# A change to a kernel

A Trainium2 kernel in raw Bass. Each change is traced through the code before it is run; then its result is given, and at the end why.

## The inputs

From the reference program:

~~~python
D_MODEL = 1024
BATCH = 1
SEQ = 1024
DEPTH = 1
DEC_BATCH = 8
DEC_SEQ = 1
PAST_LEN = 2048
PAGE_SIZE = 128
HEAD_DIM = 64
A_HEADS = 8
KV_HEADS = 2
GROUP = A_HEADS // KV_HEADS
CMP_STRIDE = 16
CMP_LEN = 2 * CMP_STRIDE
SEL_BLOCK = 64
N_SELECT = 16
WINDOW = 512
Q_BLOCK = 128
ATTN_SCALE = HEAD_DIM ** -0.5
B_HEADS = 8
B_DK = 128
B_DV = 64
HGRN_CHUNK = 32
D_FF = 4 * D_MODEL
DEEPNORM_ALPHA = (2.0 * DEPTH) ** 0.25
DEEPNORM_BETA = (8.0 * DEPTH) ** -0.25
LN_EPS = 1e-5
NEG = -1e30
FORCE = 1e6
Q_A = A_HEADS * HEAD_DIM
KV_A = 2 * KV_HEADS * HEAD_DIM
GATE_A = 3 * A_HEADS
Q_B = B_HEADS * B_DK
F_B = B_HEADS * B_DK
I_B = B_HEADS * B_DV
G_B = B_HEADS * B_DV
MERGE = 2 * D_MODEL
SPLITS = (Q_A, KV_A, KV_A, KV_A, GATE_A, Q_B, F_B, I_B, G_B, MERGE)
D_IN = Q_A + 3 * KV_A + GATE_A + Q_B + F_B + I_B + G_B + MERGE
kernel_name = 'nsa_hgrn2_deepnorm_hybrid_step'
~~~

The reference program's inputs, by name, type and shape:

~~~text
x_prompt: float32 [1, 1024, 1024]
x_sample: float32 [8, 1, 1024]
cache_cmp_kv: float32 [1, 160, 128, 2, 2, 64]
cache_sel_kv: float32 [1, 160, 128, 2, 2, 64]
cache_win_kv: float32 [1, 8, 512, 2, 2, 64]
state_hgrn: float32 [1, 8, 8, 128, 64]
page_table: int32 [8, 16]
w_in: float32 [1, 1024, 6424]
cmp_w: float32 [1, 2, 32, 64, 64]
cmp_pos: float32 [1, 2, 32, 64]
hgrn_lb_logits: float32 [2, 1024]
hgrn_norm_g: float32 [1, 64]
w_br_a: float32 [1, 512, 1024]
w_br_b: float32 [1, 512, 1024]
w_out: float32 [1, 1024, 1024]
ln1_g: float32 [1, 1024]
ln1_b: float32 [1, 1024]
w_up: float32 [1, 1024, 4096]
w_down: float32 [1, 4096, 1024]
ln2_g: float32 [1, 1024]
ln2_b: float32 [1, 1024]
~~~

## The kernel

This version passes the check below. Parts that the changes do not touch are left out, as marked.

~~~python
from contextlib import ExitStack
import numpy as np
import concourse.bass as bass
from concourse import mybir
F32 = mybir.dt.float32
F32R = mybir.dt.float32r
BF16 = mybir.dt.bfloat16
I32 = mybir.dt.int32
U32 = mybir.dt.uint32
ALU = mybir.AluOpType
ACT = mybir.ActivationFunctionType
AX = mybir.AxisListType
P = 128
D = 1024
KD = D // P
SEQ = 1024
NQ = SEQ // P
NB = 8
T = SEQ + NB
HD = 64
# ... lines 21 to 23 left out
STRIDE = 16
NCMP_P = SEQ // STRIDE
# ... lines 26 to 43 left out
CONSTS = {}
def constants():
# ... lines 46 to 73 left out
    at, out = 0, []
# ... lines 75 to 94 left out
class Steps:
    def __init__(self, eng, sem):
        self.eng, self.sem, self.n = eng, sem, 0
    def __call__(self, ins):
        ins.then_inc(self.sem, 1)
        self.n += 1
        self.eng.wait_ge(self.sem, self.n)
def hybrid_step(nc, x_p, x_s, c_cmp, c_sel, c_win, state, table, w_in, cmp_w, cmp_pos, lb_logits, norm_g,
                w_br_a, w_br_b, w_out, ln1_g, ln1_b, w_up, w_down, ln2_g, ln2_b, consts, kpos, dbias, before_d,
                y_p, y_s_out, cmp_p, sel_p, win_p, hg_p, cmp_s, sel_s, win_s, hg_s):
    with ExitStack() as ctx:
# ... lines 106 to 111 left out
        def const(name, rows=P):
            at, n = CONSTS[name]
            return K[0:rows, at:at + n]
        ident = const("ident")
        at, n = CONSTS["cmpmask"]
        masks = sb("masks", [P, at + n], BF16)
        def mask(name, i=0, n=P):
            at = CONSTS[name][0] + i * n
            return masks[:, at:at + n]
# ... lines 121 to 123 left out
        aT = sb("aT", [P, 4, T])
# ... lines 125 to 128 left out
        arena_at = (nc.sbuf_base + 31) // 32 * 32
        arena = sb("arena", [P, ARENA])
        PS = ctx.enter_context(nc.psum_tensor("PS", [P, 8, 512], F32))
        def rounded(name, base, at, *dims):
            assert base + 4 * (at + int(np.prod(dims))) <= arena_at + 4 * ARENA
            return nc.alloc_sbuf_tensor_at(name, [P, *dims], F32R, offset=base + 4 * at)
        def view(at, *dims, rows=P):
            n = int(np.prod(dims))
            assert at + n <= ARENA, (at, n)
            v = arena[0:rows, at:at + n]
            names = "abcd"[:len(dims)]
            if len(dims) > 1:
                v = v.rearrange(f"p ({' '.join(names)}) -> p {' '.join(names)}",
                                **{names[i]: dims[i] for i in range(1, len(dims))})
            return v
# ... lines 144 to 148 left out
        small = view(o, 64); o += 64
# ... lines 150 to 152 left out
        o_kept = o = (o + 7) // 8 * 8
        hA = view(o, 10, T); o += 10 * T
        kvtok = view(o, NQ, 768); o += NQ * 768
        o_kc = o; o += 2 * NCMP_P
        vcN = view(o, 2, HD, rows=NCMP_P); o += 2 * HD
        o_k = o; o += 4 * SEQ
        hG = view(o, T, rows=24)
        cmpT = view(o, 4, NCMP_P, rows=HD)
        cmpK = view(o + 256, 4, NCMP_P, rows=HD)
        posrow = arena[64:65, o:o + SEQ + 2 * NCMP_P]
        PT = [view(o, 2, 512)]
        o += SEQ + 2 * NCMP_P
# ... lines 165 to 171 stand in the diff
        xhA = rounded("x_high_att", arena_at, o_kvtok, KD, T)
        xl = rounded("x_low", xT_at, 0, KD, T)
        whA = rounded("w_high_att", arena_at, o_kvtok + KD * T, 2, KD, P)
# ... lines 175 to 185 stand in the diff
        xt_ps, xt_act, xt_dve = sem("xt_turned"), sem("xt_copied_act"), sem("xt_copied_dve")
        w_in_s = [sem(f"w_loaded{i}") for i in range(WR)]
        u_ps, u_act = sem("unit_chunk_ready"), sem("unit_chunk_copied")
        wh_act, wl_dve = sem("weight_high_parts"), sem("weight_low_parts")
        x_dve, x_pool = sem("x_whole_again_dve"), sem("x_whole_again_pool")
# ... lines 191 to 193 left out
        cp_ps, cp_act, cp_dve = sem("cmp_parts_ready"), sem("cmp_copied_act"), sem("cmp_steps_dve")
        kc_act, kc_dve = sem("compressed_k_high"), sem("compressed_k_low")
        ka_act, ka_dve, ka_pool, pos_in = sem("k_high_staged"), sem("k_low_staged"), sem("positions_staged"), sem("positions_loaded")
        q_s, ss_ps, e_act, m_dve, p_dve, q_row = (sem("q_staged"), sem("scores_ready"), sem("exp_done"), sem("max_done"),
                                      sem("probs_scaled"), sem("slope_row_set"))
        dch = sem("dve_steps")
        t_ps, t_act, t_dve, pv_ps, o_act = (sem("probs_turned"), sem("probs_copied_act"), sem("probs_copied_dve"),
# ... lines 201 to 203 left out
        wv = w_in[0].rearrange("(k p) c -> p k c", p=P)
        wv = (wv[:, 0:4], wv[:, 4:8])
        units = [(wv, C_QA + P * i, P, hA[:, i, :], ACT.Copy) for i in range(10)]
        units += [(wv, C_GLA, 24, hG, ACT.Sigmoid)]
        NU_ATT = len(units)
# ... lines 209 to 219 stand in the diff
                return [(0, P * b, P, P * b) for b in range(i + 1)]
            lo = max(0, i - 4)
            return [(1, P * b, P, P * (b - lo)) for b in range(lo, i + 1)] + [(2, 0, NCMP_P, 640)]
        def groups(j):
            bl = blocks(j)
            return [bl[:4]] + ([bl[4:]] if len(bl) > 4 else [])
        first_group = [0]
        second_groups = [0]
        for j in range(NJ):
            first_group.append(first_group[-1] + len(groups(j)))
            second_groups.append(second_groups[-1] + len(groups(j)) - 1)
        def evacuations(gr):
# ... lines 232 to 238 stand in the diff
        raww = view(o - 4096, NB, 4, P)
        ktd = view(o, 2, 512); o += 1024
        Prow = view(o, NSEL + NWIN + NCMP_S, rows=NROW)
        rk1 = view(o, NBLK_S, NBLK_S, rows=16)
        rk2 = view(o + NBLK_S * NBLK_S, NBLK_S, NBLK_S, rows=16)
# ... lines 244 to 264 left out
        before = view(o, NBLK_S, NBLK_S, rows=16)
        acc8 = view(o_kept + 4096, 2, P)
# ... lines 267 to 392 left out
        def _(sp):
# ... lines 394 to 401 left out
            sp.dma_start(posrow, kpos).then_inc(pos_in, 16)
# ... lines 403 to 412 left out
            for c in range(2):
                for part in range(2):
                    sp.dma_start(cw2[:, c, :, HD * part:HD * (part + 1)],
                                 cmp_w[0, c, STRIDE * part:STRIDE * (part + 1)].rearrange(
                                     "(q two) d e -> (two d) q e", two=2)).then_inc(cw_in, 16)
# ... lines 418 to 513 left out
        def split_product(pe, out, wh, wlow, xh, xlow):
            tiles = len(wh)
# ... lines 516 to 519 left out
        def split_high(act, n, dst):
            m = units[n][2]
            act.wait_ge(w_in_s[n % WR], 32 * (n // WR + 1))
            act.activation(dst[:, :, 0:m], wring[:, n % WR, :, 0:m], ACT.Copy).then_inc(wh_act, 1)
# ... lines 524 to 546 left out
        def _(pe):
# ... lines 548 to 564 left out
            for t in range(NQ + 1):
# ... lines 566 to 569 left out
                for j in range(6):
                    mm = pe.transpose(PS[0:n, bank + j // 4, P * (j % 4):P * (j % 4 + 1)],
                                      hA[:, 4 + j, P * t:P * t + n], ident)
                    if j == 3:
                        mm.then_inc(kt_ps, 1)
                pe.transpose(PS[0:n, bank + 1, 256:280], hG[0:24, P * t:P * t + n], ident[0:24, 0:24]).then_inc(kt_ps, 1)
            pe.wait_ge(cw_in, 16 * 16)
            pe.wait_ge(kt_dve, 3 * (NQ + 1))
            for c in range(2):
                for g in range(2):
                    for l in range(STRIDE):
                        mm = pe.matmul(PS[:, 4 + g, c * NCMP_P:(c + 1) * NCMP_P],
                                       cw64[HD * g:HD * (g + 1), c, l, :],
                                       hA[HD * g:HD * (g + 1), 4 + c, l:SEQ:STRIDE],
# ... lines 584 to 587 left out
                                   cpos[:, c, q:q + 1], start=(q == 0), stop=(q == 15))
            mm.then_inc(cp_ps, 1)
            pe.wait_ge(cp_dve, 3)
            for g in range(2):
                mm = pe.transpose(PS[0:NCMP_P, 3, HD * g:HD * (g + 1)], cmpK[:, 2 + g, :], ident[0:HD, 0:HD])
            mm.then_inc(cp_ps, 1)
# ... lines 594 to 611 stand in the diff
                g = h // 4
                if not wc:
                    spans = [(0, g, k0, min(512, P * (i + 1) - k0), k0) for k0 in range(0, P * (i + 1), 512)]
                else:
                    lo, n = P * max(0, i - 4), P * min(i + 1, 5)
                    spans = [(1, g, lo + k0, min(512, n - k0), k0) for k0 in range(0, n, 512)]
# ... lines 618 to 634 stand in the diff
                h, i, wc = job(j)
                if gi == 0:
                    pe.wait_ge(p_dve, j + 1)
                    if j >= 1:
                        pe.wait_ge(t_act, j)
                else:
                    if second_groups[j] >= 1:
                        pe.wait_ge(t_dve, second_groups[j])
# ... lines 643 to 668 stand in the diff
            for j in range(NJ + 1):
                if j + 2 < NJ:
                    scores(j + 2)
# ... lines 672 to 680 stand in the diff
            pe.matmul(PS[:, 7, 0:NB], const("pagespread", PAGES), tabf, start=True, stop=True).then_inc(pe_r, 1)
            pe.matmul(PS[0:NROW, 6, 0:24], const("ownT", NB), gates[0:NB, NQ, :], start=True, stop=True).then_inc(pe_r, 1)
            def cmp_turn(n):
                pe.wait_ge(raw_in[n % 2], 16 * (n // 2 + 1))
                for a, (c, par, q) in enumerate((c, par, q) for c in range(2) for par in range(2) for q in range(4)):
                    if a % 4 == 0 and n >= 1:
                        pe.wait_ge((cx_act, cx_dve)[c], 4 * (n - 1) + 2 * (par + 1))
                    at = 256 * (2 * q + par) + P * c
                    mm = pe.transpose(PS[:, a // 4, P * (a % 4):P * (a % 4 + 1)], raw[:, n % 2, at:at + P], ident)
# ... lines 690 to 704 left out
            for n in range(18):
# ... lines 706 to 709 left out
                if n >= 3 and n % 2:
                    b = (n - 3) // 2
                    pe.wait_ge(kv_d, b + 1)
                    pe.transpose(PS[:, 4 + 2 * (b % 2), 256:384], vct[:, b % 2, :], ident).then_inc(vc_ps, 1)
# ... lines 714 to 719 left out
            pe.matmul(PS[0:16, 1, 0:NCMP_S], const("gsum", NROW), P_cmp, start=True, stop=True).then_inc(pe_r, 1)
            pe.wait_ge(rank_s, 1)
            pe.matmul(PS[0:NROW, 6, 0:NBLK_S], const("gspread", 16), blkm[:, 3, :], start=True, stop=True).then_inc(pe_r, 1)
# ... lines 723 to 772 left out
            for b in range(NB):
                cols, r0 = slice(8 * b, 8 * b + 8), 32 * (b % 4)
# ... lines 775 to 817 left out
            for h in range(HG):
# ... lines 819 to 850 left out
                for t in range(NQ):
                    out = PS[:, bank, DV * t:DV * (t + 1)]
                    pe.matmul(out, atm[:, t, :], vt[:, t, DV * h:DV * (h + 1)], start=True, stop=False,
                              skip_group_check=True)
# ... lines 855 to 879 left out
            for s in range(NM):
                i, ci = s // 3, s % 3
                c0, cn = CHUNKS[ci]
# ... lines 883 to 886 left out
                for ab in range(2):
# ... lines 888 to 892 left out
                    split_product(pe, PS[:, 4 * (s % 2) + ab, 0:cn], [whM[:, 2 * (i % 2) + ab, k] for k in range(KD)],
                                  [wl[:, n % WR, k] for k in range(KD)], [xhM[:, k, c0:c0 + cn] for k in range(KD)],
                                  [xl[:, k, c0:c0 + cn] for k in range(KD)]).then_inc(g_ps, 1)
# ... lines 896 to 930 left out
            def up(i):
                n = U_U + i
                pe.wait_ge(wl_dve, SPLITS_U + i + 1)
                for ci, (c0, cn) in enumerate(CHUNKS):
# ... lines 935 to 937 left out
                    split_product(pe, unit_out(x, P, cn), [whM[:, i % 2, k] for k in range(KD)],
                                  [wl[:, n % WR, k] for k in range(KD)], [x1h[:, k, c0:c0 + cn] for k in range(KD)],
                                  [xl[:, k, c0:c0 + cn] for k in range(KD)]).then_inc(u_ps, 1)
            def down(g):
# ... lines 942 to 944 left out
                for t in range(NQ + 1):
                    tk = slice(P * t, P * t + toks(t))
                    for half in range(2):
                        d, cols = 18 * g + 2 * t + half, slice(512 * half, 512 * (half + 1))
                        if d >= 3:
                            pe.wait_ge(dn_dve, d - 2)
                        split_product(pe, PS[0:toks(t), 5 + d % 3, :], [u[:, j, 1, tk] for j in range(2)],
                                      [u[:, j, 0, tk] for j in range(2)], [wdh[:, j, cols] for j in range(2)],
                                      [w[:, j, cols] for j in range(2)]).then_inc(dn_ps, 1)
# ... lines 954 to 960 left out
        def _(act):
            act.wait_ge(c_in, 16)
            act.activation(masks[:, :], K[:, 0:masks.shape[1]], ACT.Copy).then_inc(mk_act, 1)
            for t in range(NQ + 1):
# ... lines 965 to 967 left out
                for half in range(2):
                    act.wait_ge(xt_ps, 2 * t + half + 1)
                    act.activation(xhA[:, 4 * half:4 * half + 4, P * t:P * t + n],
                                   PS[:, 2 * (t % 2) + half, :].rearrange("p (j n) -> p j n", j=4)[:, :, 0:n], ACT.Copy
                                   ).then_inc(xt_act, 1)
            def unit_copy(n):
                v, c, m, dst, fn = units[n]
                for ci, (c0, cn) in enumerate(CHUNKS):
                    act.wait_ge(u_ps, 3 * n + ci + 1)
                    act.activation(dst[0:m, c0:c0 + cn], unit_out(3 * n + ci, m, cn), fn).then_inc(u_act, 1)
            for n in range(NU_ATT):
                if 1 <= n < NU_ATT - 1:
# ... lines 980 to 1025 stand in the diff
            act.activation(kc1[0:HD, :, :], cmpK[:, 0:2, :], ACT.Copy).then_inc(kc_act, 1)
            exp(0)
# ... lines 1028 to 1049 stand in the diff
                act.wait_ge(dc_ps, 2 * b + 2)
                if b >= 1:
                    act.wait_ge(kv_d, b)
                act.activation(tmp1, PS[HD:P, 4 + 2 * (b % 2):6 + 2 * (b % 2), 0:256].rearrange(
                    "p c (g n) -> p c g n", g=2), ACT.Copy).then_inc(kv_a, 1)
            for n in range(16):
                for s in range(2):
# ... lines 1057 to 1059 left out
                    for g in range(2):
                        act.activation(xt_of(n, 0, s, g), PS[HD * g:HD * (g + 1), s, :].rearrange("p (q n) -> p q n", q=4),
                                       ACT.Copy).then_inc(cx_act, 1)
# ... lines 1063 to 1068 left out
            ast(act.activation(P_cmp, P_cmp, ACT.Exp, bias=dsm[:, 0:1], accum_out=dsm[:, 3:4]))
            act.wait_ge(vc_s, NB)
            for m in range(16):
                act.wait_ge(raw_in[m % 2], 16 * ((m + 16) // 2 + 1))
                act.activation(vall[:, m // 2, 8 * (m % 2):8 * (m % 2) + 8, :],
                               raw[:, m % 2, :].rearrange("p (l c) -> p l c", l=8)[:, :, P:2 * P], ACT.Copy).then_inc(v_s, 1)
# ... lines 1075 to 1077 left out
                act.activation(ktd[:, 0, :], PS[:, 4, :], ACT.Copy).then_inc(d_act, 1)
            for b in range(NB):
                act.wait_ge(d_ps, 96 + b + 1)
                act.wait_ge(sc_ps, (31, 32)[b] if b < 2 else 33 + b - 1)
                act.activation(ktd[:, b % 2, :], PS[:, 4 + b % 2, :], ACT.Copy).then_inc(d_act, 1)
# ... lines 1083 to 1090 left out
            act.activation(lbt[:, 3, :], lbt[:, 3, :], ACT.Exp).then_inc(lb_act, 1)
            act.activation(lbt[:, 4, :], lbt[:, 4, :], ACT.Exp).then_inc(lb_act, 1)
# ... lines 1093 to 1109 left out
            def decay(h):
# ... lines 1111 to 1115 left out
                act.activation(lfb, lcb, ACT.Exp, scale=-1.0).then_inc(he, 1)
                act.wait_ge(he, 2 * h + 1)
                act.activation(lcb, lcb, ACT.Exp).then_inc(he, 1)
# ... lines 1119 to 1140 left out
            act.activation(xhM[:, 0, :], xT[:, 0, :], ACT.Copy).then_inc(xh_act, 1)
            for ab in range(2):
                split_high(act, U_M + ab, whM[:, ab])
            for k in range(1, KD):
                act.activation(xhM[:, k, :], xT[:, k, :], ACT.Copy).then_inc(xh_act, 1)
# ... lines 1146 to 1175 left out
            for i in range(F_FF // P):
# ... lines 1177 to 1179 left out
                for ci, (c0, cn) in enumerate(CHUNKS):
                    act.wait_ge(u_ps, 3 * (U_U + i - (U_U - U_M)) + ci + 1)
                    act.activation(uT[g % 2][:, i % 2, 0, c0:c0 + cn], unit_out(3 * i + ci, P, cn), ACT.Relu).then_inc(relu_act, 1)
                act.wait_ge(sq_dve, i + 1)
                act.activation(uR[g % 2][:, i % 2, 1, :], uT[g % 2][:, i % 2, 0, :], ACT.Copy).then_inc(uh_act, 1)
                if i + 2 < F_FF // P:
                    split_high(act, U_U + i + 2, whM[:, i % 2])
                if i % 2 == 1:
# ... lines 1188 to 1190 left out
                    act.activation(wdh[:, :, :], wdn[:, g % 2], ACT.Copy).then_inc(wdh_act, 1)
            rn = Steps(act, l2_r)
            for t in range(NQ + 1):
# ... lines 1194 to 1198 left out
                act.activation(x1[0:n, t, :], x1[0:n, t, :], ACT.Identity, scale=rstd2[0:n, t, 1:2],
                               bias=rstd2[0:n, t, 2:3]).then_inc(l2_n, 1)
        @block.vector
        def _(dve):
            for t in range(NQ + 1):
# ... lines 1204 to 1206 left out
                for half in range(2):
                    dve.wait_ge(xt_act, 2 * t + half + 1)
                    s = (slice(None), slice(4 * half, 4 * half + 4), slice(P * t, P * t + n))
                    dve.tensor_tensor(xl[s], PS[:, 2 * (t % 2) + half, :].rearrange("p (j n) -> p j n", j=4)[:, :, 0:n],
                                      xhA[s].bitcast(F32), ALU.subtract).then_inc(xt_dve, 1)
# ... lines 1212 to 1214 left out
            for k in range(5):
                dve.tensor_tensor(xT[:, k, :], xl[:, k, :].bitcast(F32), xhA[:, k, :].bitcast(F32), ALU.add).then_inc(x_dve, 1)
# ... lines 1217 to 1226 left out
            def low_k(g):
                for br in range(2):
                    k = hA[HD * g:HD * (g + 1), 6 + 2 * br, 0:SEQ]
                    dve.tensor_copy(k1[HD:P, br, g, :], k).then_inc(ka_dve, 1)
                    dve.wait_ge(ka_act, 2 * g + br + 1)
# ... lines 1232 to 1251 stand in the diff
            cps(dve.memset(cmpK[:, :, :], 0.0))
            for c in range(2):
                s = slice(2 * c, 2 * c + 2)
                ins = dve.scalar_tensor_tensor(
                    out=cmpK[:, s, 0:NCMP_P - 1],
                    in0=PS[0:HD, 4:6, c * NCMP_P:(c + 1) * NCMP_P - 1],
                    scalar=cb[0:HD, c:c + 1], in1=cmpT[:, s, 1:NCMP_P], op0=ALU.add, op1=ALU.add)
                if c:
                    cps(ins)
            dve.wait_ge(cp_ps, 2)
            cps(dve.tensor_copy(vcN, PS[0:NCMP_P, 3, 0:P].rearrange("p (g e) -> p g e", g=2)))
# ... lines 1263 to 1268 stand in the diff
                steps.n += 1
# ... lines 1270 to 1276 stand in the diff
                    ins = dve.tensor_reduce(nm[:, 1:2], sc[:, 640:704], AX.X, ALU.max, negate=True)
                    if i == 0:
                        steps(ins)
                        steps(dve.tensor_scalar(nm[:, 1:2], nm[:, 1:2], 1e29, None, ALU.min))
                    else:
                        mark(ins)
                dve.tensor_reduce(nm[:, 0:1], sc[:, 0:n], AX.X, ALU.max, negate=True).then_inc(m_dve, 1)
            def scale(j):
                h, i, wc = job(j)
                dve.wait_ge(e_act, exps(j))
                sm = small[:, 16 * (j % 4):16 * (j % 4) + 16]
                w = 2 if wc else 1
                if wc and i == 0:
                    steps(dve.tensor_scalar(sm[:, 5:6], sm[:, 5:6], 1e-30, None, ALU.max))
# ... lines 1291 to 1309 stand in the diff
            maxima(1)
            scale(0)
            for j in range(NJ):
                if j + 2 < NJ:
                    maxima(j + 2)
                if j + 1 < NJ:
                    scale(j + 1)
# ... lines 1317 to 1323 stand in the diff
            qf = qbd.rearrange("p b r -> p (b r)")
            for g in range(2):
                for r in range(4):
                    h = 4 * g + r
                    dve.tensor_scalar(qf[HD * g:HD * (g + 1), h:h + 72 * (NB - 1) + 1:72],
                                      hA[HD * (h % 2):HD * (h % 2 + 1), h // 2, SEQ:T], HD ** -0.5, None, ALU.mult)
            dve.tensor_copy(knew[:, 0, :], hA[:, 6, SEQ:T])
            dve.tensor_copy(knew[:, 1, :], hA[:, 8, SEQ:T])
# ... lines 1332 to 1336 left out
            for half in range(2):
                dve.wait_ge(pe_r, 1)
                dve.tensor_scalar(idx[:, half, :], PS[:, 7, 0:NB], 16.0, const("half")[:, half:half + 1],
                                  ALU.mult, ALU.add).then_inc(ix_s, 1)
            dve.wait_ge(pe_r, 2)
            rs(dve.tensor_tensor(g64, PS[0:NROW, 6, 0:24],
                                 const("headsel", NROW).unsqueeze(2).to_broadcast([NROW, 8, 3]), ALU.mult))
            rs(dve.tensor_reduce(grow[:, 0:3], g64.rearrange("p (h c) -> p c h", c=3), AX.X, ALU.add))
            dve.memset(kcd[:, :, NCMP_S - 1:NCMP_S], 0.0)
            ds(dve.memset(vct[:, :, NCMP_S - 1:NCMP_S], 0.0))
            def blocks_of(b):
# ... lines 1348 to 1350 left out
                for c in range(2):
                    for g in range(2):
                        dst = kcd[:, b, :] if c == 0 else vct[:, b % 2, :]
                        ins = dve.scalar_tensor_tensor(
                            out=dst[HD * g:HD * (g + 1), 0:NCMP_S - 1],
                            in0=PS[0:HD, 4 + 2 * (b % 2) + c, NCMP_S * g:NCMP_S * (g + 1) - 1],
                            scalar=cb[0:HD, c:c + 1], in1=tmp1[:, c, g, 1:NCMP_S], op0=ALU.add, op1=ALU.add)
                ins.then_inc(kv_d, 1)
# ... lines 1359 to 1460 left out
            def turned_out(h):
                for s in (9, 10):
                    i = wstep(h, s)
                    dve.wait_ge(w_ps, i + 1)
                    c0 = 512 * (s - 9)
# ... lines 1466 to 1468 left out
            def prepare(h):
# ... lines 1470 to 1480 left out
                dve.tensor_tensor_scan(lcb, const("fresh"), lfb, 0.0, ALU.mult, ALU.add).then_inc(hs, 1)
# ... lines 1482 to 1491 left out
            for h in range(HG):
                if h >= 1 and h % 2 == 0:
                    turned_out(h - 1)
                for s in (2, 3):
                    i = wstep(h, s)
                    dve.wait_ge(w_ps, i + 1)
                    for j in range(4):
                        ins = dve.copy_predicated(atm[:, 4 * (s - 2) + j, :], maskb, PS[:, 5 + i % 3, P * j:P * (j + 1)])
                    ins.then_inc(w_dve, 1)
                for c in range(NCH):
# ... lines 1502 to 1505 left out
                    if c == 0:
                        ins = dve.tensor_copy(Sb[:, 0, :], Ub[:, 0, :])
                    else:
                        ins = dve.scalar_tensor_tensor(out=Sb[:, c, :], in0=Sb[:, c - 1, :], scalar=dec[:, c:c + 1],
                                                       in1=Ub[:, c, :], op0=ALU.mult, op1=ALU.add)
                    ins.then_inc(s_s, 1)
# ... lines 1512 to 1519 left out
                dve.tensor_reduce(hsm[:, 0:8], sqb, AX.X, ALU.add).then_inc(lb_s, 1)
# ... lines 1521 to 1554 left out
            def x_low(k):
                dve.wait_ge(xh_act, k + 1)
                dve.tensor_tensor(xl[:, k, :], xT[:, k, :], xhM[:, k, :].bitcast(F32), ALU.subtract).then_inc(xl_dve, 1)
# ... lines 1558 to 1562 left out
            for s in range(NM):
                i, ci = s // 3, s % 3
                c0, cn = CHUNKS[ci]
# ... lines 1566 to 1576 left out
            def norm(t, done):
# ... lines 1578 to 1585 left out
                dve.tensor_tensor(y, y, lng[0:n, 1, :], ALU.add).then_inc(done, 1)
            def x1_low(t):
                for half in range(2):
                    dve.wait_ge(xt1_act, 2 * t + half + 1)
                    at = (slice(None), slice(4 * half, 4 * half + 4), slice(P * t, P * t + toks(t)))
                    dve.tensor_tensor(xl[at], PS[:, 4 + 2 * (t % 2) + half, :].rearrange("p (j n) -> p j n", j=4)[:, :, 0:toks(t)],
                                      x1h[at].bitcast(F32), ALU.subtract).then_inc(x1l_dve, 1)
            dve.wait_ge(ln_in, 32)
            for t in range(NQ + 1):
# ... lines 1595 to 1597 left out
                dve.scalar_tensor_tensor(out=x1[0:n, t, :], in0=xr[0:n, t % 2, :], scalar=ALPHA,
                                         in1=PS[0:n, 2 * (t % 2):2 * (t % 2) + 2, :].rearrange("p a n -> p (a n)"),
                                         op0=ALU.mult, op1=ALU.add).then_inc(f_dve, 1)
# ... lines 1601 to 1617 left out
            def hidden_low(i):
                g = i // 2
                dve.wait_ge(uh_act, i + 1)
                dve.tensor_tensor(uR[g % 2][:, i % 2, 0, :], uT[g % 2][:, i % 2, 0, :],
                                  uR[g % 2][:, i % 2, 1, :].bitcast(F32), ALU.subtract).then_inc(ul_dve, 1)
# ... lines 1623 to 1631 left out
            def shift(t):
                dve.wait_ge(l2_g, t + 1)
                y = x1[0:toks(t), t, :]
                dve.tensor_tensor(y, y, lng[0:toks(t), 1, :], ALU.add).then_inc(y_s, 1)
            for g in range(NG + 1):
# ... lines 1637 to 1644 left out
                else:
                    for t in range(NQ + 1):
# ... lines 1647 to 1651 left out
                        for half in range(2):
# ... lines 1653 to 1657 left out
                            dve.tensor_tensor(y, y, PS[0:n, 5 + d % 3, :], ALU.add).then_inc(dn_dve, 1)
# ... lines 1659 to 1663 left out
                if g < NG:
                    dve.wait_ge(wdh_act, g + 1)
                    dve.tensor_tensor(wdl[:, g % 2], wdn[:, g % 2], wdh[:, :, :].bitcast(F32), ALU.subtract
                                      ).then_inc(wdl_dve, 1)
            shift(NQ - 1)
            shift(NQ)
        @block.gpsimd
        def _(pool):
            pool.wait_ge(u_ps, 3 * NU_ATT)
            pool.wait_ge(xt_dve, 2 * (NQ + 1))
            for k in range(5, KD):
# ... lines 1675 to 1686 stand in the diff
                b, half = (n % 16) // 2, n % 2
                if n >= 2:
                    pool.wait_ge(d_ps, 4 * (n - 1) if n <= 17 else 64 + 2 * (n - 17))
                if n >= 18:
                    pool.wait_ge(v_s, n - 17)
# ... lines 1692 to 1735 left out
~~~

## The check

Each version is built for the chip and then run in the instruction-level simulator with its race detector on. The run must end, and the outputs must be finite and agree with the reference within bounds. A version can fail by a data race, a semaphore race, a deadlock, NaN or inf, wrong values, a read of memory that it has not written, or a refusal by the build. The simulator fills memory that was never written with NaN and refuses most reads of bytes that still belong to an earlier tile. The race detector takes semaphore waits and drains, with what follows from them, as order. Queue order serves between TensorE's matmuls and transposes, except in the row-tile case below; on another engine it does not order a compute instruction's write after an earlier compute instruction's read, whatever the distance. It also counts as data races, when nothing orders them, two engines on one PSUM bank and 32-partition quadrant, reads included; two matmuls from different row tiles of one tiling mode into one bank and quadrant; and two Pool instructions in which different Q7 cores both read or both write the same 16 partitions, the cores being counted from each operand's start partition. A wait on an engine's compute instruction covers its earlier compute instructions. Most reads of SBUF or PSUM bytes last written under another tensor's name are refused, padding included.

## Change 1, to the kernel above

~~~diff
--- before.py
+++ after.py
@@ -165,7 +165,7 @@
         o_q = o; o += 2 * SEQ
         cw64 = view(o, 2, STRIDE, P)
         xs = view(o + SEQ, 3, D)
-        PT += [view(o, 2, 512)]; o += SEQ
+        PT += [view(o, 2, 512), view(o_kept + 5 * T, 2, 512)]; o += SEQ
         o_q1 = o; o += SEQ
         pr = view(o, 2, SEQ); o += 2 * SEQ
         o_kvtok = o_kept + 10 * T
@@ -175,11 +175,11 @@
         wl = rounded("w_low", wring_at, 0, WR, KD, P)
         k1 = rounded("k_high_twice", arena_at, o_k, 2, 2, SEQ)
         k2 = [[rounded(f"k_low{br}{g}", arena_at, o_kept + tile * T, SEQ) for g, tile in enumerate(tiles)]
-              for br, tiles in enumerate(((7, 4), (9, 5)))]
+              for br, tiles in enumerate(((7, 6), (9, 8)))]
         kc1 = rounded("kc_high_twice", arena_at, o_kc, 2, NCMP_P)
         kc2 = rounded("kc_low", arena_at, o, 2, NCMP_P)
         q1 = [rounded("q_high_low0", arena_at, o_q, SEQ), rounded("q_high_low1", arena_at, o_q1, SEQ)]
-        q2 = [rounded("q_high0", arena_at, o_q + SEQ, SEQ), rounded("q_high1", arena_at, o_kept + 6 * T, SEQ)]
+        q2 = [rounded("q_high0", arena_at, o_q + SEQ, SEQ), rounded("q_high1", arena_at, o_kept + 4 * T, SEQ)]
         ph = sem("phase_done")
         c_in, mk_act = sem("consts_loaded"), sem("masks_ready")
         x_in = [sem(f"x_in{i}") for i in range(3)]
@@ -209,11 +209,11 @@
         CHUNKS = [(T // 3 * i, T // 3) for i in range(3)]
         def unit_out(x, m, cn):
             return PS[0:m, x % 5, 0:cn]
-        heads = [(h, i) for h in range(8) for i in range(NQ)]
-        NJ = 2 * len(heads)
+        NJ = 16 * NQ
+        NOUT = 4 * NQ
         def job(j):
-            h, i = heads[j // 2]
-            return h, i, j % 2
+            pair, i, wc, two = j // 32, j // 4 % NQ, j // 2 % 2, j % 2
+            return 2 * pair + two, i, wc
         def blocks(j):
             h, i, wc = job(j)
             if not wc:
@@ -232,7 +232,7 @@
             full = sum(n == P for _, _, n, _ in gr)
             return [(P, 0, P * full)] * (full > 0) + [(NCMP_P, P * full, P * (full + 1))] * (full < len(gr))
         def exps(j):
-            return 3 * (j // 2) + (1 if j % 2 == 0 else 3)
+            return 6 * (j // 4) + (1, 2, 4, 6)[j % 4]
         NSEL, NWIN = PAST + 1, WINDOW + 1
         o = o_kept
         raw = view(o, 2, 8 * 256); o += 2 * 8 * 256
@@ -594,18 +594,18 @@
             def scores(j):
                 h, i, wc = job(j)
                 if j % 16 == 0:
-                    pe.wait_ge(q_s, 2 * (h + 1))
-                    pe.wait_ge(q_row, 2 * (h + 1))
+                    pe.wait_ge(q_s, 4 * (j // 16 + 1))
+                    pe.wait_ge(q_row, 4 * (j // 16 + 1))
                 if j % 64 == 0:
                     pe.wait_ge(ka_act, 2 * (h // 4 + 1))
                     pe.wait_ge(ka_dve, 4 * (h // 4 + 1))
-                    pe.wait_ge(ka_pool, 2 * (h // 4 + 1))
+                    pe.wait_ge(ka_pool, (2, 5)[h // 4])
                 if j == 0:
                     pe.wait_ge(mk_act, 1)
-                if j == 1:
+                if j == 2:
                     pe.wait_ge(kc_act, 1)
                     pe.wait_ge(kc_dve, 2)
-                    pe.wait_ge(ka_pool, 5)
+                    pe.wait_ge(ka_pool, 3)
                 if j >= 2:
                     pe.wait_ge(e_act, exps(j - 2))
                 qa, qb = q1[h % 2][:, P * i:P * (i + 1)], q2[h % 2][0:65, P * i:P * (i + 1)]
@@ -618,17 +618,17 @@
                 n = spans[-1][3] + spans[-1][4]
                 adds = [(n - P, mask("causal"))] + ([(0, mask("winlow"))] if wc and i >= 4 else [])
                 for br, g, k0, n, col in spans:
-                    out = PS[:, 2 * wc + col // 512, col % 512:col % 512 + n]
+                    out = PS[:, 2 * (j % 2) + col // 512, col % 512:col % 512 + n]
                     pe.matmul(out, qa, k1[:, br, g, k0:k0 + n], start=True, stop=False)
                     mine = [(c, m) for c, m in adds if col <= c < col + n]
                     mm = pe.matmul(out, qb, k2[br][g][0:65, k0:k0 + n], start=False, stop=True)
                     for c, m in mine:
-                        mm = pe.matmul(PS[:, 2 * wc + c // 512, c % 512:c % 512 + P], mask("ident"), m, start=False,
+                        mm = pe.matmul(PS[:, 2 * (j % 2) + c // 512, c % 512:c % 512 + P], mask("ident"), m, start=False,
                                        stop=True, skip_group_check=True)
                 if wc:
-                    pe.matmul(PS[:, 3, 128:128 + NCMP_P], qa, kc1[:, g, :], start=True, stop=False)
-                    mm = pe.matmul(PS[:, 3, 128:128 + NCMP_P], qb, kc2[0:65, g, :], start=False, stop=True)
-                    mm = pe.matmul(PS[:, 3, 128:128 + NCMP_P], mask("ident"), mask("cmpmask", i, NCMP_P), start=False, stop=True,
+                    pe.matmul(PS[:, 2 * (j % 2) + 1, 128:128 + NCMP_P], qa, kc1[:, g, :], start=True, stop=False)
+                    mm = pe.matmul(PS[:, 2 * (j % 2) + 1, 128:128 + NCMP_P], qb, kc2[0:65, g, :], start=False, stop=True)
+                    mm = pe.matmul(PS[:, 2 * (j % 2) + 1, 128:128 + NCMP_P], mask("ident"), mask("cmpmask", i, NCMP_P), start=False, stop=True,
                                    skip_group_check=True)
                 mm.then_inc(ss_ps, 1)
             def turn(j, gi):
@@ -643,26 +643,25 @@
                 for b, (br, k0, n, col) in enumerate(groups(j)[gi]):
                     mm = pe.transpose(PS[0:n, 4 + gi, P * b:P * (b + 1)], pr[:, j % 2, col:col + n], ident)
                 mm.then_inc(t_ps, 1)
-            def pv(j, gi):
-                h, i, wc = job(j)
-                g = h // 4
-                if gi == 0:
-                    pe.wait_ge(t_act, j + 1)
-                    if j % 2 == 0 and j >= 4:
-                        pe.wait_ge(o_act, j // 2 - 1)
-                else:
-                    pe.wait_ge(t_dve, second_groups[j] + 1)
-                last_g = gi == len(groups(j)) - 1
-                for b, (br, k0, n, col) in enumerate(groups(j)[gi]):
+            def pv(n):
+                h, i, wc = job(2 * n)
+                g, j1 = h // 4, 2 * n + 1
+                pe.wait_ge(t_act, j1 + 1)
+                pe.wait_ge(t_dve, second_groups[j1 + 1])
+                if wc == 0 and n >= 4:
+                    pe.wait_ge(o_act, n // 2 - 1)
+                bl = blocks(2 * n)
+                for b, (br, k0, r, col) in enumerate(bl):
                     if br == 2:
                         v = vcN[:, g, :]
                     else:
                         at = 384 + 256 * br + HD * g
                         v = kvtok[:, k0 // P, at:at + HD]
-                    first = wc == 0 and gi == 0 and b == 0
-                    last = wc == 1 and last_g and b == len(groups(j)[gi]) - 1
-                    mm = pe.matmul(PS[HD * (h % 2):HD * (h % 2 + 1), 6 + i % 2, 0:P], v[0:n, :], PT[j % 2][0:n, gi, P * b:P * (b + 1)],
-                                   start=first, stop=last)
+                    for two in range(2):
+                        mm = pe.matmul(PS[HD * two:HD * (two + 1), 6 + i % 2, 0:P], v[0:r, :],
+                                       PT[(2 * n + two) % 3][0:r, b // 4, P * (b % 4):P * (b % 4 + 1)],
+                                       start=(wc == 0 and b == 0), stop=(wc == 1 and b == len(bl) - 1),
+                                       skip_group_check=True)
                 mm.then_inc(pv_ps, 1)
             scores(0)
             scores(1)
@@ -672,9 +671,8 @@
                 if j < NJ:
                     for gi in range(len(groups(j))):
                         turn(j, gi)
-                if j >= 1:
-                    for gi in range(len(groups(j - 1))):
-                        pv(j - 1, gi)
+                if j >= 2 and j % 2 == 0:
+                    pv(j // 2 - 1)
             pe.drain().then_inc(ph, 1)
             pe.wait_ge(ph, 3)
             pe.wait_ge(dve_r, 1)
@@ -980,46 +978,46 @@
                     act.wait_ge(u_ps, 3 * n)
                     split_high(act, n + 1, whA[:, (n + 1) % 2])
                 unit_copy(n)
-            def stage_q(h):
-                if h >= 2:
-                    act.wait_ge(ss_ps, 16 * (h - 1))
-                q = hA[HD * (h % 2):HD * (h % 2 + 1), h // 2, 0:SEQ]
-                act.activation(q1[h % 2][HD * (h % 2):HD * (h % 2 + 1), :], q, ACT.Copy, scale=HD ** -0.5).then_inc(q_s, 1)
-                if h == 1:
-                    act.wait_ge(ka_dve, 8)
-                act.activation(q2[h % 2][0:HD, :], q, ACT.Copy, scale=HD ** -0.5).then_inc(q_s, 1)
+            def stage_q(n):
+                cols = slice(512 * (n % 2), 512 * (n % 2 + 1))
+                if n >= 2:
+                    act.wait_ge(ss_ps, 16 * (n - 1))
+                for two in range(2):
+                    q = hA[HD * two:HD * (two + 1), n // 2, cols]
+                    act.activation(q1[two][HD * two:HD * (two + 1), cols], q, ACT.Copy, scale=HD ** -0.5).then_inc(q_s, 1)
+                    act.activation(q2[two][0:HD, cols], q, ACT.Copy, scale=HD ** -0.5).then_inc(q_s, 1)
             def stage_k(g):
                 for br in range(2):
                     act.activation(k1[0:HD, br, g, :], hA[HD * g:HD * (g + 1), 6 + 2 * br, 0:SEQ], ACT.Copy
                                    ).then_inc(ka_act, 1)
             act.wait_ge(kt_ps, 2 * (NQ + 1))
             stage_k(0)
-            stage_q(0)
             act.wait_ge(cp_ps, 1)
             act.wait_ge(kt_ps, 2 * (NQ + 1))
             act.activation(cmpT.rearrange("p (c g) n -> p g c n", c=2),
                            PS[HD:P, 4:6, 0:2 * NCMP_P].rearrange("p g (c n) -> p g c n", c=2), ACT.Copy
                            ).then_inc(cp_act, 1)
+            stage_q(0)
+            stage_q(1)
             def exp(j):
                 h, i, wc = job(j)
+                sc = PS[:, 2 * (j % 2):2 * (j % 2) + 2, :].rearrange("p a n -> p (a n)")
                 act.wait_ge(m_dve, j + 1)
                 if j >= 2:
                     act.wait_ge(t_ps, first_group[j - 1])
                 if not wc:
                     n = P * (i + 1)
-                    act.activation(pr[:, 0, 0:n], PS[:, 0:2, :].rearrange("p a n -> p (a n)")[:, 0:n], ACT.Exp,
+                    act.activation(pr[:, j % 2, 0:n], sc[:, 0:n], ACT.Exp,
                                    bias=small[:, 16 * (j % 4):16 * (j % 4) + 1],
                                    accum_out=small[:, 16 * (j % 4) + 4:16 * (j % 4) + 5]).then_inc(e_act, 1)
                 else:
                     for w, (c0, n) in enumerate(((0, P * min(i + 1, 5)), (640, NCMP_P))):
-                        act.activation(pr[:, 1, c0:c0 + n], PS[:, 2:4, :].rearrange("p a n -> p (a n)")[:, c0:c0 + n],
-                                       ACT.Exp, bias=small[:, 16 * (j % 4) + w:16 * (j % 4) + w + 1],
+                        act.activation(pr[:, j % 2, c0:c0 + n], sc[:, c0:c0 + n], ACT.Exp, bias=small[:, 16 * (j % 4) + w:16 * (j % 4) + w + 1],
                                        accum_out=small[:, 16 * (j % 4) + 4 + w:16 * (j % 4) + 5 + w]).then_inc(e_act, 1)
             def out(n):
-                h, i = heads[n]
-                act.wait_ge(pv_ps, first_group[2 * n + 2])
-                act.activation(aT[HD * (h % 2):HD * (h % 2 + 1), h // 2, P * i:P * (i + 1)],
-                               PS[HD * (h % 2):HD * (h % 2 + 1), 6 + i % 2, 0:P], ACT.Copy).then_inc(o_act, 1)
+                pair, i = n // NQ, n % NQ
+                act.wait_ge(pv_ps, 2 * n + 2)
+                act.activation(aT[:, pair, P * i:P * (i + 1)], PS[:, 6 + i % 2, 0:P], ACT.Copy).then_inc(o_act, 1)
             act.wait_ge(kt_ps, 2 * (NQ + 1))
             act.wait_ge(cp_ps, 2)
             act.wait_ge(cp_dve, 4)
@@ -1028,22 +1026,22 @@
             exp(1)
             for j in range(NJ):
                 act.wait_ge(t_ps, first_group[j] + 1)
-                if j >= 2:
-                    act.wait_ge(pv_ps, first_group[j - 1])
+                if j >= 3:
+                    act.wait_ge(pv_ps, (j - 3) // 2 + 1)
                 ev = evacuations(groups(j)[0])
                 for e, (r, c0, c1) in enumerate(ev):
-                    ins = act.activation(PT[j % 2][0:r, 0, c0:c1], PS[0:r, 4, c0:c1], ACT.Copy)
+                    ins = act.activation(PT[j % 3][0:r, 0, c0:c1], PS[0:r, 4, c0:c1], ACT.Copy)
                     if e == len(ev) - 1:
                         ins.then_inc(t_act, 1)
                 if j + 2 < NJ:
                     exp(j + 2)
-                if j % 2 == 0 and j >= 2:
-                    out(j // 2 - 1)
+                if j % 4 == 2 and j >= 6:
+                    out(j // 4 - 1)
                 if j == 2:
                     stage_k(1)
-                if j % 16 == 4 and j // 16 + 1 < 8:
+                if j % 16 == 4 and 1 <= j // 16 < 7:
                     stage_q(j // 16 + 1)
-            out(len(heads) - 1)
+            out(NOUT - 1)
             act.drain().then_inc(ph, 1)
             act.wait_ge(ph, 3)
             def part1(b):
@@ -1232,20 +1230,20 @@
                     dve.wait_ge(ka_dve, 4 * g + 2 * br + 1)
                     dve.tensor_tensor(k2[br][g][0:HD, :], k, k1[HD * g:HD * (g + 1), br, g, :].bitcast(F32), ALU.subtract
                                       ).then_inc(ka_dve, 1)
-            def slope_row(h):
-                if h >= 2:
-                    dve.wait_ge(ss_ps, 16 * (h - 1))
-                if h == 1:
-                    dve.wait_ge(ka_act, 4)
-                dve.tensor_scalar(q2[h % 2][64:65, :], const("fresh")[64:65, :], 0.0, 2.0 ** -(h + 1), ALU.mult, ALU.add
-                                  ).then_inc(q_row, 1)
-                dve.wait_ge(q_s, 2 * h + 1)
-                at, to = slice(HD * (h % 2), HD * (h % 2 + 1)), slice(HD * (1 - h % 2), HD * (2 - h % 2))
-                dve.scalar_tensor_tensor(out=q1[h % 2][to, :], in0=hA[at, h // 2, 0:SEQ], scalar=HD ** -0.5,
-                                         in1=q1[h % 2][at, :].bitcast(F32), op0=ALU.mult, op1=ALU.subtract).then_inc(q_row, 1)
+            def slope_row(n):
+                cols = slice(512 * (n % 2), 512 * (n % 2 + 1))
+                if n >= 2:
+                    dve.wait_ge(ss_ps, 16 * (n - 1))
+                for two in range(2):
+                    dve.tensor_scalar(q2[two][64:65, cols], const("fresh")[64:65, cols], 0.0, 2.0 ** -(2 * (n // 2) + two + 1),
+                                      ALU.mult, ALU.add).then_inc(q_row, 1)
+                    dve.wait_ge(q_s, 4 * n + 2 * two + 1)
+                    at, to = slice(HD * two, HD * (two + 1)), slice(HD * (1 - two), HD * (2 - two))
+                    dve.scalar_tensor_tensor(out=q1[two][to, cols], in0=hA[at, n // 2, cols], scalar=HD ** -0.5,
+                                             in1=q1[two][at, cols].bitcast(F32), op0=ALU.mult, op1=ALU.subtract
+                                             ).then_inc(q_row, 1)
             dve.wait_ge(kt_ps, 2 * (NQ + 1))
             low_k(0)
-            slope_row(0)
             cps = Steps(dve, cp_dve)
             dve.wait_ge(cp_act, 1)
             cps(dve.tensor_copy(cb[:, 0:2], PS[0:HD, 2, 0:2]))
@@ -1263,6 +1261,8 @@
             dve.tensor_copy(kc1[HD:P, :, :], cmpK[:, 0:2, :]).then_inc(kc_dve, 1)
             dve.wait_ge(kc_act, 1)
             dve.tensor_tensor(kc2[0:HD, :, :], cmpK[:, 0:2, :], kc1[0:HD, :, :].bitcast(F32), ALU.subtract).then_inc(kc_dve, 1)
+            slope_row(0)
+            slope_row(1)
             steps = Steps(dve, dch)
             def mark(ins):
                 ins.then_inc(dch, 1)
@@ -1270,7 +1270,7 @@
             def maxima(j):
                 h, i, wc = job(j)
                 dve.wait_ge(ss_ps, j + 1)
-                sc = PS[:, 2 * wc:2 * wc + 2, :].rearrange("p a n -> p (a n)")
+                sc = PS[:, 2 * (j % 2):2 * (j % 2) + 2, :].rearrange("p a n -> p (a n)")
                 nm = small[:, 16 * (j % 4):16 * (j % 4) + 4]
                 n = P * (i + 1) if not wc else P * min(i + 1, 5)
                 if wc:
@@ -1291,19 +1291,19 @@
                 steps(dve.reciprocal(sm[:, 8:8 + w], sm[:, 4:4 + w]))
                 gt = gates[:, i, 3 * h:3 * h + 3]
                 if wc:
-                    mark(dve.tensor_scalar(pr[:, 1, 640:704], pr[:, 1, 640:704], sm[:, 9:10], gt[:, 0:1], ALU.mult, ALU.mult))
+                    mark(dve.tensor_scalar(pr[:, j % 2, 640:704], pr[:, j % 2, 640:704], sm[:, 9:10], gt[:, 0:1], ALU.mult, ALU.mult))
                 n = P * (i + 1) if not wc else P * min(i + 1, 5)
-                dve.tensor_scalar(pr[:, wc, 0:n], pr[:, wc, 0:n], sm[:, 8:9], gt[:, 1 + wc:2 + wc], ALU.mult, ALU.mult
+                dve.tensor_scalar(pr[:, j % 2, 0:n], pr[:, j % 2, 0:n], sm[:, 8:9], gt[:, 1 + wc:2 + wc], ALU.mult, ALU.mult
                                   ).then_inc(p_dve, 1)
             def second(j):
                 if len(groups(j)) < 2:
                     return
                 dve.wait_ge(t_ps, first_group[j] + 2)
-                if j >= 2:
-                    dve.wait_ge(pv_ps, first_group[j - 1])
+                if j >= 3:
+                    dve.wait_ge(pv_ps, (j - 3) // 2 + 1)
                 ev = evacuations(groups(j)[1])
                 for e, (r, c0, c1) in enumerate(ev):
-                    ins = dve.tensor_copy(PT[j % 2][0:r, 1, c0:c1], PS[0:r, 5, c0:c1])
+                    ins = dve.tensor_copy(PT[j % 3][0:r, 1, c0:c1], PS[0:r, 5, c0:c1])
                     if e == len(ev) - 1:
                         ins.then_inc(t_dve, 1)
             maxima(0)
@@ -1317,7 +1317,7 @@
                 second(j)
                 if j == 2:
                     low_k(1)
-                if j % 16 == 4 and j // 16 + 1 < 8:
+                if j % 16 == 4 and 1 <= j // 16 < 7:
                     slope_row(j // 16 + 1)
             ds = Steps(dve, dst2)
             ds(dve.memset(qbd[:, :, :], 0.0))
@@ -1675,12 +1675,14 @@
                 pool.tensor_tensor(xT[:, k, :], xl[:, k, :].bitcast(F32), xhA[:, k, :].bitcast(F32), ALU.add).then_inc(x_pool, 1)
             pool.wait_ge(pos_in, 16)
             pool.wait_ge(kt_ps, 2 * (NQ + 1))
-            for g in range(2):
-                if g:
-                    pool.wait_ge(cp_ps, 1)
-                for br in range(2):
-                    pool.tensor_copy(k2[br][g][64:65, :], posrow[:, 0:SEQ]).then_inc(ka_pool, 1)
+            for br in range(2):
+                pool.tensor_copy(k2[br][0][64:65, :], posrow[:, 0:SEQ]).then_inc(ka_pool, 1)
             pool.tensor_copy(kc2[64:65, :, :], posrow[:, SEQ:].rearrange("a (g n) -> a g n", g=2)).then_inc(ka_pool, 1)
+            pool.wait_ge(ka_act, 4)
+            pool.wait_ge(ka_dve, 8)
+            pool.wait_ge(ka_pool, 2)
+            for br in range(2):
+                pool.tensor_copy(k2[br][1][64:65, :], k2[br][0][64:65, :].bitcast(F32)).then_inc(ka_pool, 1)
             pool.wait_ge(ix_s, 2)
             for n in range(32):
                 src = (c_cmp if n < 16 else c_sel)[0].rearrange("n (r l) c g d -> (n r) (l c g d)", l=8)
~~~

### Trace

1. The diff, hunk by hunk.
 - Layout: a third `PT` slot at `o_kept + 5*T`. `k2[0][1]` and `k2[1][1]` move to hA tiles 6 and 8, and `q2[1]` moves to tile 4.
 - Jobs: `NJ = 128`, `NOUT = 32`. Job order becomes pair, i, wc, two. `exps` changes.
 - PE scores: waits on q_s, q_row, ka_pool; banks `2*(j%2)`.
 - PE pv: per job pair, both heads into one bank, partitions 0-63 and 64-127.
 - ACT: `stage_q(n)` by half columns, moved after `cp_act`; `exp`, `out` and `PT[j%3]` evacuation.
 - DVE: `slope_row(n)`, moved after kc2; banks and slots follow j%2 and j%3.
 - Pool: g=1 position rows copied from `k2[br][0]` after new waits.

2. Job mapping. j=0,1 are heads 0,1, i=0, wc=0; j=2,3 the same heads with wc=1; j=4 has i=1; j=32 is head 2; j=127 is head 7, i=7, wc=1. ACT increments e_act once for wc=0 and twice for wc=1, giving 1,2,4,6 after j=0..3. `6*(j//4)+(1,2,4,6)[j%4]` agrees.

3. Does early staging overwrite live bytes? `q2[1]` is tile 4, and `q1[1]` starts at o_q+3·SEQ, inside cw64 (o_q+2·SEQ, 4096 words). The compression matmuls read both, and `mm.then_inc(cp_ps, 1)` follows them. ACT passes `act.wait_ge(cp_ps, 1)` before `stage_q(0)`; DVE passes `dve.wait_ge(cp_ps, 2)` before `slope_row(0)`. The tile 4 transposes are covered by kt_ps. Both writers are ordered.

4. Half-column staging. n covers jobs 16n..16n+15, with i in 0-3 for even n and 4-7 for odd n, which matches `cols`. n=0,1 are staged up front. n=2 is staged at j=20 and waits ss_ps 16, the last use of that half; scores(32) waits q_s 12 and q_row 12. n=7 is staged at j=100. The DVE wait `4*n + 2*two + 1` is the q1 copy of that head. The slope is 2^-(2·pair+two+1), that is 2^-(h+1). ACT's rewrite of q1 follows DVE's earlier read because the counted scores had waited for q_row.

5. `k2[0][1]` in tile 6. Its rows 0-63 held K of g=0, and row 64 holds the first row of K for g=1. low_k(1) writes rows 0-63 after `ka_act >= 3` (stage_k(0) has read) and `ka_dve >= 5` (low_k(0) has read). Tile 8 has 4 and 7. Row 64 is written by Pool only after `ka_act` 4 and `ka_dve` 8, the last reads by ACT and DVE; kt_ps covers PE. The source `k2[br][0][64:65]` was written under that name and `ka_pool >= 2` waits for it, as Pool's own queue would not suffice. Operands start at partition 64 in and out, hence one core. `knew` reads columns SEQ:T, while k2 ends at SEQ.

6. Position source and PT[0]. posrow is row 64 of the bytes where PT[0] lies. Could ACT's evacuation at j=0 overwrite it before Pool reads? Pool now makes only three posrow reads. PE issues scores(2), with `ka_pool >= 3`, `kc_act` 1 and `kc_dve` 2, before turn(0); the evacuation waits for t_ps 1. All posrow and cmpK reads come first. At j=64, `(2, 5)[1]` is 5, the fifth Pool increment.

7. Removed waits at scores(1). It formerly carried the kc waits; now it has wc=0 and writes bank 2 only. DVE's reader of bank 2 is the `cb` copy, cp_dve 1, and PE has already passed `cp_dve >= 3`. Bank 3 is read for vcN; its first new writer is scores(3), behind scores(2)'s kc_dve wait, which follows the vcN copy on DVE. The cmp scores first appear at scores(2), which has the waits. The Trainium skill's page "PSUM — Partial Sum Buffer" makes the guard bank × quadrant; these are separate banks or ordered.

8. Steady score banks and pr. scores(j) waits exps(j-2), the same parity; m_dve put maxima(j-2) before that exp. exp(j) waits `first_group[j-1]`, all turns through j-2, so pr slot j%2 is free. The small slots j%4 keep {0,1} for wc=0 and {2,3} for wc=1. The reuse of columns 8-9 by a later reciprocal follows e_act, then t_ps, then p_dve of the earlier scale.

9. Three PT slots. PT[2] spans tile 5, 1024 of 1032 words, whose PE reads ended before cp_ps 1. Evacuation 3 into slot 0 waits pv_ps 1; pv(0) read jobs 0,1. Evacuation 4 waits 1, 5 waits 2, 127 waits 63; each covers job j-3. DVE's `second` uses the same count. pv(n) waits t_act 2n+2 and `second_groups[2n+2]`, so both heads' copies are complete.

10. Is there a cycle? PE runs pv(n) at iteration 2n+2. Evacuation 2n+1 needs pv_ps n, that is pv(n-1), two iterations earlier. turn(4) needs evacuation 3, which needs pv(0) at PE iteration 2. At j=2, DVE's low_k(1) waits for stage_k(1), which follows exp(4); that needs maxima(4), already issued by DVE, and turn(2), which needs scale(2) from DVE iteration 1. At startup, ACT's stage_q(0), (1) have no wait, and scores(0) needs DVE's kc2, which needs cp_dve 4 and ACT's kc1, neither of which depends on scores. The last pv is 63 at j=128. No cycle appears.

11. Outputs. out(0) at j=6 waits pv_ps 2; out(30) falls at j=126 and out(31) follows. pv(4) reuses bank 6 after o_act 1, and pv(6) bank 7 after o_act 2. Parity i%2 continues across pairs, since 8 is even.

12. pv groups. The two heads' accumulations in one bank interleave. Does one start erase the other? The same PSUM page states that first_mm clears bits for the bank × the quadrants written, and groups in different quadrants are independent. Partitions 0-63 and 64-127 share none. K begins at partition 0 for both, so the row position does not separate them. `b//4, b%4` reproduces the groups `bl[:4]`, `bl[4:]`; r=64 for the compressed block matches its evacuation. The full 128-row copy into `aT[:, pair]` puts head two at HD·two.

13. Mask and compressed columns. Column 512 and column 640 fall in bank 2(j%2)+1 at 0 and 128. The start at 128 comes after the window span and its masks are finished. `sc[:, 640:704]` agrees in maxima and exp.

14. Later phase. Pool's k2 writes are done before PE's drain through ka_pool 5. `acc8` overlaps the new q2[1] bytes; its first writer is left out. Uses of `heads` in the omitted lines are not visible either.

15. Weighing: no fault found. The riskiest new access is Pool's write to row 64 of tiles 6 and 8, over live K of g=1; `pool.wait_ge(ka_act, 4)` and `pool.wait_ge(ka_dve, 8)` close it. Next is PT[0] over posrow, closed by scores(2)'s `ka_pool` 3. The version is forecast to pass, with residual risk in unseen lines.

Verdict before the run: it passes the check (chance of passing: 86 in 100).

### Result

The version passed the check. It also gave the right result on a Trainium2 chip.

## Why change 1 passed

A near version deadlocked:

~~~text
DeadlockException: Deadlock detected!
simulate(): machine quiescent with 21 timeline(s) still parked — deadlock:
  core 0 I-13052: parked on SemWait { wait: SyncWait { sync_type: semaphore, id: 134, ant_name: Some("scores_ready"), wait_mode: sem_ge_imm, wait_value: Some(16), wait_reg: None }, receive_overhead_ns: 8 }
  core 0 I-15558: parked on SemWait { wait: SyncWait { sync_type: semaphore, id: 134, ant_name: Some("scores_ready"), wait_mode: sem_ge_imm, wait_value: Some(16), wait_reg: None }, receive_overhead_ns: 7 }
[cut]
~~~

From that version to this one:

~~~diff
--- before.py
+++ after.py
@@ -1040,6 +1040,6 @@
                 if j == 2:
                     stage_k(1)
-                if j % 16 == 4 and j // 16 + 2 < 8:
-                    stage_q(j // 16 + 2)
+                if j % 16 == 4 and 1 <= j // 16 < 7:
+                    stage_q(j // 16 + 1)
             out(NOUT - 1)
             act.drain().then_inc(ph, 1)
@@ -1318,6 +1318,6 @@
                 if j == 2:
                     low_k(1)
-                if j % 16 == 4 and j // 16 + 2 < 8:
-                    slope_row(j // 16 + 2)
+                if j % 16 == 4 and 1 <= j // 16 < 7:
+                    slope_row(j // 16 + 1)
             ds = Steps(dve, dst2)
             ds(dve.memset(qbd[:, :, :], 0.0))
~~~

The easiest place to break was the refill of the q halves inside the attention loop. `stage_q(n)` on ACT and `slope_row(n)` on DVE both wait for `ss_ps` at `16 * (n - 1)`. Both sit on queues that must keep running for PE to produce more scores: `scores(j)` waits `pe.wait_ge(e_act, exps(j - 2))`, and each exp needs `m_dve` from DVE.

The passing guard is `if j % 16 == 4 and 1 <= j // 16 < 7`, with argument `j // 16 + 1`. The first refill is n=2 at j=20. By then ACT has issued exp(22), which waits for maxima(22) and so for 23 scores, while the wait asks for 16. In general the wait is j-4, and j+3 scores are already counted.

The near version called `stage_q(j // 16 + 2)` from j=4. There n=2 waits for 16, but exp(6) is the last exp ahead of it, so PE can issue no score beyond scores(8), which makes nine. exp(7) stands behind the wait, and 16 is never reached. Two timelines parked on `scores_ready` with `wait_value: Some(16)` fit this; they are likely `stage_q(2)` and `slope_row(2)`. The deciding rule comes from the code: a wait in a queue must not need work queued behind it.

The trace in hindsight. The forecast was right. Step 4 placed the deciding call: "n=2 is staged at j=20 and waits ss_ps 16". It showed that the half is free to overwrite, but not that 16 scores can be reached with only the exps up to exp(22) ahead of the wait. Step 10, which looked for cycles, covered the start, `low_k(1)` and the PT slots, and left this refill wait out. The missing count is 23 against 16. Step 14 rested on left-out lines for `acc8`. The simulator pass settles that no deadlock occurs and that the outputs hold; the chip run gave the right result separately.

To carry over. When a refill is moved to another trip of a loop whose engines feed each other, count how many producer steps the work already queued ahead of its wait allows, and compare that with the awaited value on each engine that waits.
